# A change to a kernel

A Trainium2 kernel in Tile. Each change is traced through the code before it is run; then its result is given, and at the end why.

## The inputs

From the reference program:

~~~python
D_MODEL = 1024
BATCH = 1
SEQ = 1024
DEPTH = 1
DEC_BATCH = 1
DEC_SEQ = 64
PAST_LEN = 256
CHUNK = 64
N_META = 16
D_MIX = D_MODEL
H_GDN = 4
GDN_DK = 128
GDN_DV = 128
CONV_W = 4
CONV_DIM = H_GDN * (2 * GDN_DK + GDN_DV)
H_MLA = 4
Q_LORA = 384
KV_LORA = 256
DN = 128
DR = 64
DV_MLA = 128
ROPE_BASE = 10000.0
SM_SCALE = (DN + DR) ** -0.5
QB = 128
D_FF = 2816
EPS = 1e-6
L2_EPS = 1e-6
PROJ_SIZES = (CONV_DIM, H_GDN * GDN_DV, H_GDN, H_GDN, Q_LORA, KV_LORA, DR)
N_PROJ = sum(PROJ_SIZES)
kernel_name = 'hymba_gdn_mla_macaron_stream_step'
_drawn_inputs = setup_inputs
def setup_inputs(seed: int = 0) -> dict:
    key = jax.random.key(seed)
    ks = iter(jax.random.split(key, 40))
    f32 = jnp.float32
    nrm = lambda shape, scale: jax.random.normal(next(ks), shape, f32) * scale
    gain = lambda shape: 1.0 + 0.05 * jax.random.normal(next(ks), shape, f32)
    a_log = jnp.log(jax.random.uniform(next(ks), (DEPTH, H_GDN), f32, 1.0, 16.0))
    dt = jnp.exp(jax.random.uniform(next(ks), (DEPTH, H_GDN), f32, np.log(1e-3), np.log(1e-1)))
    dt_bias = dt + jnp.log(-jnp.expm1(-dt))
    return {
        'x_prompt': nrm((BATCH, SEQ, D_MODEL), 1.0),
        'x_sample': nrm((DEC_BATCH, DEC_SEQ, D_MODEL), 1.0),
        'cache_mla_ckv': nrm((DEPTH, DEC_BATCH, N_META + PAST_LEN, KV_LORA), 1.0),
        'cache_mla_krope': nrm((DEPTH, DEC_BATCH, N_META + PAST_LEN, DR), 1.0),
        'state_gdn': nrm((DEPTH, DEC_BATCH, H_GDN, GDN_DK, GDN_DV), GDN_DK ** -0.5),
        'state_conv': nrm((DEPTH, DEC_BATCH, CONV_W - 1, CONV_DIM), 1.0),
        'meta': nrm((N_META, D_MODEL), 1.0),
        'ffn1_norm': gain((DEPTH, D_MODEL)),
        'ffn1_wg': nrm((DEPTH, D_MODEL, D_FF), D_MODEL ** -0.5),
        'ffn1_wu': nrm((DEPTH, D_MODEL, D_FF), D_MODEL ** -0.5),
        'ffn1_wd': nrm((DEPTH, D_FF, D_MODEL), D_FF ** -0.5),
        'mix_norm': gain((DEPTH, D_MODEL)),
        'w_in': nrm((DEPTH, D_MODEL, N_PROJ), D_MODEL ** -0.5),
        'conv_w': nrm((DEPTH, CONV_W, CONV_DIM), CONV_W ** -0.5),
        'a_log': a_log,
        'dt_bias': dt_bias,
        'gdn_norm': gain((DEPTH, GDN_DV)),
        'q_norm': gain((DEPTH, Q_LORA)),
        'kv_norm': gain((DEPTH, KV_LORA)),
        'w_uq': nrm((DEPTH, Q_LORA, H_MLA * (DN + DR)), Q_LORA ** -0.5),
        'w_ukv': nrm((DEPTH, KV_LORA, H_MLA * (DN + DV_MLA)), KV_LORA ** -0.5),
        'w_out': nrm((DEPTH, D_MIX, D_MODEL), D_MIX ** -0.5),
        'ffn2_norm': gain((DEPTH, D_MODEL)),
        'ffn2_wg': nrm((DEPTH, D_MODEL, D_FF), D_MODEL ** -0.5),
        'ffn2_wu': nrm((DEPTH, D_MODEL, D_FF), D_MODEL ** -0.5),
        'ffn2_wd': nrm((DEPTH, D_FF, D_MODEL), D_FF ** -0.5),
        'final_norm': gain((D_MODEL,)),
    }
def setup_inputs(seed=0):
    import zlib
    import numpy as np
    out = dict(_drawn_inputs(seed))
    spreads = {}
    factors = {'gdn_norm': 2.834, 'q_norm': 8.0, 'ffn2_norm': 3.066}
    for name, (base, spread) in spreads.items():
        noise = np.random.default_rng([zlib.crc32(name.encode()), seed]).standard_normal(out[name].shape)
        drawn = base * np.exp(spread * noise) if base else spread * noise
        out[name] = jnp.asarray(drawn.astype(out[name].dtype))
    for name, factor in factors.items():
        out[name] = (out[name] * factor).astype(out[name].dtype)
    return out
~~~

## The kernel

This version passes the check below. Parts that the changes do not touch are left out, as marked.

~~~python
from contextlib import ExitStack
import math
from collections import Counter
import numpy as np
import concourse.bass as bass
import concourse.tile as tile
from concourse import mybir
F32 = mybir.dt.float32
F32R = mybir.dt.float32r
I32 = mybir.dt.int32
AF = mybir.ActivationFunctionType
ALU = mybir.AluOpType
AX = mybir.AxisListType
PSUM = bass.MemoryType.PSUM
DRAM = bass.MemoryType.DRAM
P = 128
DM = 1024
DFF = 2816
NF = DFF // P
NS = 64
NM = 16
NPR = 1024
T_ = NS + NM + NPR
NC = 272
EPS = 1e-6
# ... lines 26 to 29 left out
CH = [(0, 336), (336, 384), (720, 384)]
TT = [(0, 80)] + [(80 + 128 * i, 128) for i in range(8)]
CT = [(0, 1, 2), (3, 4, 5), (6, 7, 8)]
# ... lines 33 to 86 left out
def bank(s):
    return s.ps.tile([P, 512], F32, tag="b", name="bk", bufs=8)
def rsqrt(s, wk, dst, src, n, w, scale, eps, pool=False):
    V, G = s.nc.vector, s.nc.gpsimd
    v = wk.tile([P, w], F32, tag=f"rs_v{w}", name="rs_v", bufs=1)
    r = wk.tile([P, w], F32, tag=f"rs_r{w}", name="rs_r", bufs=1)
    q = wk.tile([P, w], F32, tag=f"rs_q{w}", name="rs_q", bufs=1)
    V.tensor_scalar(v[:n], src, scale, eps, ALU.mult, ALU.add)
    V.tensor_scalar(r[:n].bitcast(I32), v[:n].bitcast(I32), -0.5, 1597463007.0, ALU.mult, ALU.add)
    for i in range(3):
        to = dst if i == 2 else r[:n]
        if pool:
            G.tensor_tensor(q[:n], r[:n], r[:n], ALU.mult)
            G.tensor_tensor(q[:n], q[:n], v[:n], ALU.mult)
            G.tensor_scalar(q[:n], q[:n], -0.5, 1.5, ALU.mult, ALU.add)
            G.tensor_tensor(to, q[:n], r[:n], ALU.mult)
        else:
            V.scalar_tensor_tensor(q[:n], r[:n], -0.5, r[:n], ALU.mult, ALU.mult)
            V.tensor_tensor(q[:n], q[:n], v[:n], ALU.mult)
            V.scalar_tensor_tensor(to, q[:n], 1.5, r[:n], ALU.add, ALU.mult)
def norm_chunk(s, c, X, x, src, free, gain, wk, ready, have=lambda k: lambda: 0.0, mixed=True):
    nc, T = s.nc, s.tasks
    off, w = CH[c]
    V, G = nc.vector, nc.gpsimd
# ... lines 111 to 116 left out
    dg = wk.tile([P, 3, P], F32, tag="dg", name="dg", bufs=CAPS["dg"])
    for gi in range(3):
        V.tensor_scalar(dg[:, gi, :], s.ident, r[:, gi:gi + 1], None, ALU.mult)
    yield "b"
    rb = grab(s)
    for gi, t in enumerate(CT[c]):
        lo, n = TT[t][0] - off, TT[t][1]
# ... lines 124 to 144 left out
def stats(s, c, accs, gain, X, x, wk, ready):
    nc, T = s.nc, s.tasks
    yield 0, "b", lambda: nc.complete(*accs)
    st = grab(s)
    for gi, t in enumerate(CT[c]):
        lo = TT[t][0] - CH[c][0]
# ... lines 151 to 155 left out
def take_in(s, t, src, X, wk, hp, ss, fl, after=(), squares=(), before=()):
    nc, T = s.nc, s.tasks
    c = t // 3
    gi, lo, n = t % 3, TT[t][0] - CH[c][0], TT[t][1]
    yield (0, "xr") + tuple(after)
    T.take("xr")
    pool, tags, size, bufs = (s.wdp, ("wdh", "wdl"), DM, 2) if t % 8 < 4 else (hp, ("hh", "hl"), T_, 3)
    xr = f32(pool.tile([P, size], F32R, tag=tags[t % 2], name="xr", bufs=bufs))[:, :DM]
# ... lines 164 to 175 left out
def take_out(s, c, dst, b, n, h, fl, done):
    nc = s.nc
    if h and c == 0:
        yield 0, fl.wait(0, 1, 2)
# ... lines 180 to 192 left out
def take_norm(s, c, ss, X, x, gain, wk, fl, ready):
    yield 0, fl.wait(*CT[c])
    yield from norm_chunk(s, c, X, x, ss, (), gain, wk, ready, lambda k: fl.wait(*[(t, k // 4) for t in CT[c]]), c > 0)
def final_turn(s, c, h, XG, fl, bs, after=()):
    nc, T = s.nc, s.tasks
    for gi, t in enumerate(CT[c]):
        yield (0, "b", fl.wait(*[("g", c, m) for m in range(4 * h, 4 * h + 4)])) + tuple(after)
        o, n = TT[t]
        lo = o - CH[c][0]
# ... lines 202 to 204 left out
        bs[gi, h] = (b, nc.complete(b))
def final_chunk(s, c, sums, fl, bs, dst, wk, tag, own):
    nc, T = s.nc, s.tasks
    yield 0, "b"
    st = grab(s)
    added = fl.wait(*[("s", c, m) for m in range(1, 8) if m not in own])
    for i, m in enumerate(own + (0,)):
        yield 0, lambda: nc.complete(sums[m]) if m in sums else None, added if not m else lambda: 0.0
        for gi, t in enumerate(CT[c]):
            lo = TT[t][0] - CH[c][0]
# ... lines 215 to 225 left out
    pool, bufs, size, name = s.pools[tag]
    ys = [f32(pool.tile([P, size], F32R, tag=name + g, name="fy", bufs=bufs))[:, :DM] for g in "hl"]
    ys.append(s.wp.tile([P, DM], F32, tag="raw", name="fy", bufs=s.raw_bufs))
    for h in range(2):
        hs = slice(512 * h, 512 * h + 512)
        for gi, t in reversed(list(enumerate(CT[c]))):
# ... lines 232 to 241 left out
    T.free(tag, of=ys[1])
# ... lines 243 to 245 left out
    for dst, src in parts:
        s.nc.sync.dma_start(dst, src)
PASSES = ((0, 0), (0, 1), (1, 0))
def mm3(nc, out, a, b, start, stop):
    for i, (x, y) in enumerate(PASSES):
        nc.tensor.matmul(out, a[x], b[y], start=(start and i == 0), stop=(stop and i == 2))
LATENCY = {"tensor": {"tensor": 0.0, "vector": 0.2, "scalar": 0.2}, "vector": {"vector": 0.13, "scalar": 0.13, "gpsimd": 0.16, "tensor": 0.22},
           "scalar": {"vector": 0.14, "scalar": 0.14, "gpsimd": 0.16, "tensor": 0.24}, "gpsimd": {"vector": 0.08, "scalar": 0.08, "gpsimd": 0.1, "tensor": 0.16}}
class Clock:
    def __init__(self, nc):
        self.nc = nc
        self.at = dict.fromkeys(("tensor", "vector", "scalar", "gpsimd", "sync"), 0.0)
        self.done = {}
        self.used = {}
        self.rings = {}
        self.free = {}
# ... lines 262 to 272 left out
    def lag(self, *tiles):
        return max(0.0, self.complete(*tiles) - self.at["tensor"])
    def complete(self, *tiles):
        return max(self.done[x.tensor.name][0] for x in tiles) + 0.2
    def when(self, have, key):
        def f():
            x = have.get(key)
            return None if x is None else self.complete(*(x if isinstance(x, tuple) else (x,)))
        return f
# ... lines 282 to 330 left out
    def tile(self, shape, dtype, name, tag=None, bufs=1):
        t = self.p.tile(shape, dtype, tag=tag or name, name=name, bufs=bufs)
        self.clock.slot(t, (id(self), tag or name), bufs)
        return t
class Timed:
    def __init__(self, clock, name, eng):
        self.clock, self.name, self.eng = clock, name, eng
# ... lines 338 to 344 left out
class Tasks:
# ... lines 346 to 348 left out
        self.tasks = []
    def add(self, gen, rank):
        i = next((i for i, t in enumerate(self.tasks) if t[0] > rank), len(self.tasks))
        self.tasks.insert(i, [rank, gen, self.clock.at["tensor"], (), ()])
# ... lines 353 to 355 left out
    def free(self, *names, of=None):
        for n in names:
            self.idle[n].append(self.clock.used[of.tensor.name] + 0.2 if of is not None else self.clock.last)
            self.idle[n].sort()
    def ready(self, task):
# ... lines 361 to 396 left out
CAPS = {"sg": 4, "nt": 4, "hf": 2, "h": 3, "wd": 2, "wh": 1, "xr": 8, "ol": 2, "rawh": 1, "dg": 1, "b": 8, "raw": 2, "w": 3, "wz": 1, "wk": 2, "ext": 2, "cv": 2, "u0": 3, "u1": 3, "u2": 3, "zs": 4, "M": 4,
        "hb": 2, "D": 1, "qe": 3, "kt": 3, "bv": 3, "PT": 3, "AT": 2, "Z": 1, "iA": 2, "iB": 2, "X": 2, "Uf": 2, "U": 2, "wT": 2, "us": 2, "on": 1,
        "qt": 2, "tq": 2, "cq": 4, "kn": 2, "att": 5, "pp": 4, "pT0": 3, "pT1": 3, "of": 2}
def grab(s):
    s.tasks.take("b")
    return bank(s)
class Weight:
    def __init__(self, tag, src, a, n, raw="raw"):
        self.tag, self.src, self.a, self.n, self.raw = tag, src, a, n, raw
        self.lo = "vector"
# ... lines 407 to 409 left out
def weights(s, items):
    nc, T = s.nc, s.tasks
    raws = []
    for i, x in enumerate(items):
        while len(raws) < len(items) and (len(raws) < i + 2 or items[len(raws)].raw != "raw"):
# ... lines 415 to 417 left out
            if y.raw == "raw":
                raws.append(s.wp.tile([P, 1024], F32, tag="raw", name="raw", bufs=s.raw_bufs)[:, :y.a * y.n])
            else:
                raws.append(f32(s.fh.tile([P, T_], F32R, tag="hh", name="raw", bufs=CAPS["h"]))[:, :y.a * y.n])
# ... lines 422 to 438 left out
class Flags(dict):
    def add(self, name, t=0.0):
        self[name] = t
    def wait(self, *names):
        return lambda: max(self[n] for n in names) if all(n in self for n in names) else None
# ... lines 444 to 451 left out
def ffn(s, X, xs, W, wk, hp, ready, order, after):
    nc, T = s.nc, s.tasks
    V, A = nc.vector, nc.scalar
    wg, wu, wd = W
    sg, hs, fl = {}, {}, Flags()
# ... lines 457 to 466 left out
    def gated(j, c, b):
        off, w = CH[c]
        yield 0, "hf", lambda: nc.complete(sg[j, c]) if (j, c) in sg else None
        T.take("hf")
        if j not in hs:
            h_tiles(j)
        f = wk.tile([P, 384], F32, tag="hf", name="hf", bufs=CAPS["hf"])
        h, l = [x[:, off:off + w] for x in hs[j]]
        V.tensor_tensor(f[:, :w], b[:, :w], sg[j, c][:, :w], ALU.mult)
        T.free("b", "sg")
        A.copy(h, f[:, :w])
        yield
        V.tensor_tensor(l, f[:, :w], f32(h), ALU.subtract)
        T.free("hf")
        fl.add((j, c), nc.complete(*hs[j]))
    def product(w, c, out, j, last):
        yield 0, "b", split_w(nc, w), ready.wait((c, 0))
        b = grab(s)
        for k in range(8):
            if k:
                yield 0, ready.wait((c, k))
            mm3(nc, b[:, :CH[c][1]], [x[:, k, :] for x in w.w], [x[:, k, :] for x in xs[c]], k == 0, k == 7)
# ... lines 489 to 491 left out
    def passes(bs, ws, movs, first, last):
        for i, (x, y) in enumerate(PASSES):
# ... lines 494 to 497 left out
        bs = [grab(s) for c in range(3)]
# ... lines 499 to 505 left out
    def gu(j, skip=False):
# ... lines 507 to 511 left out
        yield from all_chunks(wu[j], gated, j)
# ... lines 513 to 518 left out
    def down(j):
        for m in range(8):
            yield (0, "b", "b", "b", split_w(nc, wd[j]), split_w(nc, wd[j + 1])) + ((fl.wait(*[(i, c) for i in (j, j + 1) for c in range(3)]),) if not m else ())
# ... lines 522 to 529 left out
    for c in range(3):
        for i, (w, out, j) in enumerate(((wg[0], silu, 0), (wu[0], gated, 0), (wg[1], silu, 1))):
            T.add(product(w, c, out, j, c == 2), 50 + 3 * c + i)
    yield from gu(1, True)
    for j in range(2, NF, 2):
        yield from gu(j)
        yield from down(j - 2)
        if j < NF - 2:
            yield from gu(j + 1)
    j = NF - 2
# ... lines 540 to 542 left out
    for c in order:
        o, w = CH[c]
        yield from product(wg[j + 1], c, silu, j + 1, c == order[-1])
        yield from product(wu[j + 1], c, gated, j + 1, c == order[-1])
        bs = {}
        for i, m in [(i, m) for i in (0, 1) for m in range(4)] + [(i, m) for m in range(4, 8) for i in (0, 1)]:
            if not i:
                yield 0, "b", split_w(nc, wd[j]), fl.wait((j, c))
                bs[m] = grab(s)
            else:
                yield 0, split_w(nc, wd[j + 1]), fl.wait((j + 1, c))
            mm3(nc, bs[m][:, :w], [x[:, m, :] for x in wd[j + i].w], [x[:, o:o + w] for x in hs[j + i]], i == 0, i == 1)
            if i:
# ... lines 556 to 562 stand in the diff
    def __init__(self, px, p):
        self.px, self.p = px, p
        self.h, self.l = {}, {}
    def new(self, k, dtype=F32):
        return self.px.tile([P, 4, F], dtype, tag=f"s{self.p}{k}", name=f"s{self.p}{k}")
    def high(self, nc, i, src, tile=None):
        self.h[i] = tile or self.new(i, F32R)
        nc.scalar.copy(self.h[i], src)
# ... lines 571 to 626 stand in the diff
        for h in (0, 1):
            yield nc.lag(rb), waits(c, h)
            at, dst = src(c, h), raws[2 * i + h]
            for k in range(4):
                V.scalar_tensor_tensor(dst[:, k, :], rb[:, :F], gain[:, 4 * h + k:4 * h + k + 1], at[:, k, :], ALU.mult, ALU.mult)
            if h:
                T.free("b")
            op = (0, 1, 7, 2)[2 * i + h]
# ... lines 635 to 663 stand in the diff
        s.tasks.caps[name] = len(tiles)
        s.tasks.idle[name] = [0.0] * len(tiles)
    def take(self):
        self.s.tasks.take(self.name)
        self.n += 1
        return self.tiles[(self.n - 1) % len(self.tiles)]
def half_loads(s, seq, wg, wu, rings, raw):
    nc = s.nc
    for e, (j, ps) in enumerate(seq):
        for n, w, k in (("rA", wg, 0), ("rL", wu, 0), ("rH", wu, 4)):
            yield 0, n
            t = rings[n].take()
            nc.sync.dma_start(t.rearrange("p (k n) -> p k n", n=P), w[:, k:k + (8 if n == "rA" else 4), j * P:(j + 1) * P])
# ... lines 677 to 683 stand in the diff
            A.copy(h[:, 512 * i:512 * i + 512], x)
        yield nc.lag(h)
        for i, (n, x) in enumerate(zip(names, srcs)):
            o = slice(512 * i, 512 * i + 512)
# ... lines 688 to 695 stand in the diff
            rs = [(raw[e, "rA"], slice(0, 1024))]
            if i:
                yield 0, nc.when(raw, (e, "rL")), nc.when(raw, (e, "rH"))
                rs = [(raw[e, "r" + x], slice(o, o + 512)) for x, o in (("L", 0), ("H", 512))]
            for x, o in rs:
                A.copy(h[:, o], x)
            yield nc.lag(h)
            for x, o in rs:
# ... lines 704 to 734 stand in the diff
        yield nc.lag(h), nc.when(W, (e, "S0"))
        nc.vector.tensor_tensor(l, raw[e, "rH"], f32(h), ALU.subtract)
        W[e, "B1"] = h, l
        T.free("rH")
def plain_steps(s, js, W, x, ready, tmp, hd, done):
    nc, T = s.nc, s.tasks
    V, A = nc.vector, nc.scalar
    hbs = []
    def gated(e, c, bs):
        yield 0, "sg"
        T.take("sg")
        t = tmp.tile([P, 384], F32, tag="sg", name="sg", bufs=CAPS["sg"])[:, :F]
        A.activation(t, bs[0][:, :F], AF.Silu)
        T.free("b")
        yield nc.lag(t), lambda: nc.complete(bs[1]) if len(bs) > 1 else None
        if not c:
            T.take("hb")
            hbs.append(tmp.tile([P, 2 * F], F32, tag="hb", name="hb", bufs=CAPS["hb"]))
        V.tensor_tensor(hbs[e][:, F * c:F * c + F], bs[1][:, :F], t, ALU.mult)
        T.free("b", "sg")
        if c:
            yield nc.lag(hbs[e])
# ... lines 757 to 778 stand in the diff
    last = {"S1": "S", "T0": "T", "A1": "A", "B1": "B"}
    def silu(t, key, fl):
        yield nc.lag(t)
        A.activation(t, t, AF.Silu)
        fl.add(key, nc.complete(t))
    def second(t, u, hb, fl, key):
        yield 0, fl.wait(key)
        V.tensor_tensor(hb[:, F:], t, u, ALU.mult)
        T.free(("sg", "nt")[key[1]], "nt")
        fl.add(("h2", key[1]))
    def first(b, t, hb, fl, p, j):
        yield 0, fl.wait(("g1", p))
        V.tensor_tensor(hb[:, :F], b[:, :F], t, ALU.mult)
        T.free("b", "sg")
        yield 0, fl.wait(("h2", p))
        yield nc.lag(hb)
# ... lines 795 to 801 stand in the diff
                new = name in ("P1", "P5", "P2")
                tag = {"P1": "sg", "P5": "nt", "P6": ("sg", "nt")[p]}.get(name)
                need = ["b"] * new + [tag] * (tag is not None) + ["hb"] * (name == "P7")
                yield (0, *need, ready.wait((p, i)), nc.when(W, (e, op)))
                if new:
                    bs[p, bk] = grab(s)
                b = bs[p, bk]
                w, y = W[e, op], (x[p].h[i], x[p].l[i])
                for k in range(4):
                    for n, (u, v) in enumerate(PASSES):
                        nc.tensor.matmul(b[:, :F], w[u][:, k * P:k * P + P], y[v][:, k, :], start=(new and k + n == 0), stop=(k + n == 5), skip_group_check=not new)
                if tag:
                    T.take(tag)
                    t = sn[p, name] = tmp.tile([P, 384], F32, tag=tag, name="sn", bufs=CAPS[tag])[:, :F]
                    A.copy(t, b[:, :F])
                elif name == "P3":
                    V.tensor_tensor(sn[p, "P6"], b[:, :F], sn[p, "P6"], ALU.add)
                    T.free("b")
                    T.add(silu(sn[p, "P6"], ("g2", p), fl), -1)
                elif name == "P7":
                    V.tensor_tensor(sn[p, "P5"], b[:, :F], sn[p, "P5"], ALU.add)
                    T.take("hb")
                    hbs[p] = tmp.tile([P, 2 * F], F32, tag="hb", name="hb", bufs=CAPS["hb"])
                    T.add(second(sn[p, "P6"], sn[p, "P5"], hbs[p], fl, ("g2", p)), -1)
                elif name == "P2":
                    V.tensor_tensor(sn[p, "P1"], b[:, :F], sn[p, "P1"], ALU.add)
# ... lines 828 to 835 left out
def down_loads(s, wd, slots, W):
    nc, T = s.nc, s.tasks
    raws = []
    def load(j):
        yield 0, "raw"
        T.take("raw")
        raws.append(s.wp.tile([P, 1024], F32, tag="raw", name="raw", bufs=s.raw_bufs))
        nc.sync.dma_start(raws[-1], wd[j * P:(j + 1) * P, :])
    yield from load(0)
    for j in range(NF):
        if j + 1 < NF:
            yield from load(j + 1)
        name, tiles = slots[j]
# ... lines 849 to 851 left out
        nc.scalar.copy(h, raws[j])
        yield nc.lag(h)
        nc.vector.tensor_tensor(l, raws[j], f32(h), ALU.subtract)
        W[j] = tuple(t.rearrange("p (k n) -> p k n", n=P) for t in (h, l))
        T.free("raw")
def inner_loads(s, hd, raw, slots, done, hs):
    nc, T = s.nc, s.tasks
    raws = []
    def load(g):
        yield 0, "ir", done.wait(*[(2 * g + i, p) for i in (0, 1) for p in (0, 1)])
        T.take("ir")
        raws.append(raw(g))
        for i in (0, 1):
            nc.sync.dma_start(raws[g][:, i, :], hd[2 * g + i])
    yield from load(0)
    for g in range(NF // 2):
        if g + 1 < NF // 2:
            yield from load(g + 1)
        name, tiles = slots(g)
# ... lines 871 to 873 left out
        for i in (0, 1):
            nc.scalar.copy(h[:, i, :], raws[g][:, i, :])
            yield nc.lag(h)
            nc.vector.tensor_tensor(l[:, i, :], raws[g][:, i, :], f32(h[:, i, :]), ALU.subtract)
# ... lines 878 to 880 left out
def down(s, R, x4, W, hs, free, last_group, after):
    nc, T = s.nc, s.tasks
# ... lines 883 to 890 left out
    def ready(j):
# ... lines 892 to 913 left out
def start(ctx, tc, cst, vecs, raw_bufs=2, w_bufs=3):
# ... lines 915 to 919 left out
    s.tasks = Tasks(nc, CAPS)
    s.pc = ctx.enter_context(tc.tile_pool(name="const", bufs=1))
    s.wp = ctx.enter_context(Pool(nc, tc.tile_pool(name="wp", bufs=1)))
    s.ps = ctx.enter_context(Pool(nc, tc.tile_pool(name="ps", bufs=8, space=PSUM)))
    s.dram = ctx.enter_context(tc.tile_pool(name="dram", bufs=1, space=DRAM))
    s.ident = s.pc.tile([P, P], F32, name="ident")
    s.ones = s.pc.tile([P, P], F32, name="ones")
    nc.vector.memset(s.ones, 1.0)
    s.vec = s.pc.tile([P, P], F32, name="vec")
    s.at = {}
    r = 0
    for name, ap in vecs:
        s.at[name] = s.vec[:, r:r + ap.shape[0]]
        r += ap.shape[0]
    return s
def start2(s, cst, vecs, wk):
    nc, T = s.nc, s.tasks
# ... lines 937 to 939 left out
    at = 0
# ... lines 941 to 957 left out
    nc, T = s.nc, s.tasks
# ... lines 959 to 975 left out
    nc, T = s.nc, s.tasks
# ... lines 977 to 989 left out
    nc, T = s.nc, s.tasks
# ... lines 991 to 1019 left out
def proj_gates(s, xs, ws, wk, ready):
    nc, T = s.nc, s.tasks
    for t in range(9):
        c = t // 3
        lo, n = TT[t][0] - CH[c][0], TT[t][1]
        for k in range(8):
            if k:
                yield 0, ready.wait((c, k)), split_w(nc, ws[k // 2])
            else:
                yield 0, "b", ready.wait((c, k)), split_w(nc, ws[0])
# ... lines 1030 to 1034 left out
def gate_tile(s, t, n, b, wk):
    nc, T = s.nc, s.tasks
# ... lines 1037 to 1053 left out
    lo = TT[t][0] - CH[t // 3][0]
# ... lines 1055 to 1057 left out
def rope(s, wk, dst, src, t, n, a):
# ... lines 1059 to 1062 left out
    lo, hi = dst[:, :, 0:32], dst[:, :, 32:64]
# ... lines 1064 to 1071 left out
def gates(s, wk, a_log, dt_bias):
    nc, T = s.nc, s.tasks
    gp = s.gp
    V, A = nc.vector, nc.scalar
    def tmp(n, shape=(P, 9, 4)):
        return wk.tile(list(shape), F32, name=n)
    def keep(n, shape=(P, 9, 4)):
        return gp.tile(list(shape), F32, name=n)
# ... lines 1080 to 1118 left out
    fl = lambda ap: ap.rearrange("p a b -> p (a b)")
# ... lines 1120 to 1150 left out
    nc, T = s.nc, s.tasks
# ... lines 1152 to 1177 left out
    nc, T = s.nc, s.tasks
    V = nc.vector
# ... lines 1180 to 1186 left out
        V.tensor_copy(e[:, 0:3], s.at["state"].rearrange("p (r j) -> p r j", r=3)[:, :, j])
# ... lines 1188 to 1238 left out
def gdn_group(s, h, c, got, M, state, wk, outs):
    nc, T = s.nc, s.tasks
    V, G, A = nc.vector, nc.gpsimd, nc.scalar
    off, w = CH[c]
    cst = s.cst
    lo = [TT[t][0] - off for t in CT[c]]
    take, free = T.take, T.free
# ... lines 1246 to 1249 left out
        return wk.tile(list(shape), dt, tag=tag, name=f"{name}g{h}{c}", bufs=bufs)
# ... lines 1251 to 1253 left out
    fl = lambda ap: ap.rearrange("p a b -> p (a b)")
# ... lines 1255 to 1268 left out
    src = s.rows.rearrange("(k r) b -> k r b", k=3)[:, r:r + 3, :].rearrange("k a b -> k (a b)")
# ... lines 1270 to 1351 left out
    bs, qs, sd = tl("bs", [P, 3], bufs=2), tl("qs", [P, 3], bufs=5), tl("sd", [P, 4], bufs=4)
# ... lines 1353 to 1371 left out
    def expand(name, src, tag):
        dst = hold(name, tag=tag)
# ... lines 1374 to 1415 left out
    if c == 0:
        take("M")
        M.append(s.hp.tile([P, P], F32, tag="M", name="M0", bufs=CAPS["M"]))
# ... lines 1419 to 1470 left out
    ss, sq = tl("oss", [P, 3], bufs=4), tl("usq", [P, P])
# ... lines 1472 to 1480 left out
    on = hold("on")
# ... lines 1482 to 1489 left out
    of = fl(tl("of", tag="on"))
# ... lines 1491 to 1497 left out
def store(s, dst, src, tag=None):
# ... lines 1499 to 1501 left out
        s.tasks.free(tag, of=src)
def pair(pool, name, shape, bufs=1):
    return tuple(pool.tile(list(shape), F32R, tag=f"{name}{i}", name=f"{name}{i}", bufs=bufs) for i in "hl")
def put(s, parts, done=None):
    nc = s.nc
    for dst, src, scale in parts:
# ... lines 1508 to 1512 left out
    for dst, src, scale in parts:
# ... lines 1514 to 1521 left out
    nc, T = s.nc, s.tasks
# ... lines 1523 to 1536 left out
def latent_tile(s, wk, t, n, b, gkv, outs):
    nc, T = s.nc, s.tasks
    yield 0, "tq"
    T.take("tq")
    ss = wk.tile([P, 1], F32, tag="ss", name="ss", bufs=3)
# ... lines 1542 to 1552 left out
    for r0, nr, seq, o0 in rows_out(t):
# ... lines 1554 to 1561 left out
def mla_queries(s, pr, q3, wk, ws, cqs, fl):
    nc, T = s.nc, s.tasks
# ... lines 1564 to 1568 left out
    for c in range(3):
        off, w = CH[c]
        for t in CT[c]:
            o, n = TT[t]
            lo = o - off
            yield 0, "b", "qt", split_w(nc, wr), fl.wait((c, 0))
            b = grab(s)
            for k in range(3):
                if k:
                    yield 0, fl.wait((c, k))
# ... lines 1579 to 1590 left out
    nc, T = s.nc, s.tasks
# ... lines 1592 to 1599 left out
def query_split(s, c, k, tk, tag, cqs, fl):
    nc, T = s.nc, s.tasks
# ... lines 1602 to 1604 left out
    yield nc.lag(tk), "cq", fl.wait("pool")
    T.take("cq")
    cqs[c, k] = [x[:, :CH[c][1]] for x in pair(s.mw1, "cq", [P, 384], CAPS["cq"])]
    hi, lo = cqs[c, k]
# ... lines 1609 to 1611 left out
    T.free(tag, of=tk)
    s.loads_left -= 1
    fl.add((c, k), nc.complete(lo))
def query_rope(s, wk, t, b):
    nc, T = s.nc, s.tasks
# ... lines 1617 to 1632 left out
    lo = s.qr[64:P, :, o:o + n]
# ... lines 1634 to 1645 left out
    nc, T = s.nc, s.tasks
# ... lines 1647 to 1677 left out
    nc, T = s.nc, s.tasks
# ... lines 1679 to 1702 left out
    nc, T = s.nc, s.tasks
# ... lines 1704 to 1716 left out
def mla_attend(s, wk, h, t, kv, fl):
    nc, T = s.nc, s.tasks
    V = nc.vector
    take, free = T.take, T.free
    o, n = TT[t]
    pieces = []
# ... lines 1723 to 1738 left out
    yield (0, "pp", "att") + ("b",) * nb + (fl.wait(*want),)
    take("pp", "att")
    wk = wk()
# ... lines 1742 to 1799 left out
    def fetch(i0, b):
        ks = keys[i0:i0 + 4]
        copy = V.tensor_copy if (i0 // 4) % 2 else nc.scalar.copy
# ... lines 1803 to 1832 left out
    of = s.w2.tile([P, 384], F32, tag="of", name="mof", bufs=2)[:, :P]
# ... lines 1834 to 1848 left out
def gdn_tasks(s, got, state_gdn, wk, outs):
    for h in range(H):
        M = []
        for c in range(3):
            s.tasks.add(gdn_group(s, h, c, got[h], M, state_gdn[h], wk, outs), 1 + 3 * h + c)
def out_in(s, c, x, ready, pool, tag, pause=0):
    nc, T = s.nc, s.tasks
    for k in range(8):
        yield pause, s.o_done.wait((c, k)), tag
# ... lines 1858 to 1861 left out
def out_split(s, c, k, o, tag, XH, XL, ready):
# ... lines 1863 to 1868 left out
    ready.add((c, k), nc.complete(XL))
    s.tasks.free(tag, of=o)
# ... lines 1871 to 1873 left out
def out_proj(s, cs, xs, ws, ready, evac, cond):
    nc, T = s.nc, s.tasks
    for m in range(8):
        yield (0, split_w(nc, ws[m]), cond) + ("b",) * len(cs)
        bs = [grab(s) for c in cs]
        for k in range(8):
            if k:
                yield 0, ready.wait(*[(c, k) for c in cs])
            else:
                yield 0, ready.wait(*[(c, 0) for c in cs])
            for i, (x, y) in enumerate(PASSES):
# ... lines 1885 to 1890 left out
def layer_kernel(tc, cst, x_prompt, x_sample, cache_mla_ckv, cache_mla_krope, state_gdn, state_conv, meta,
# ... lines 1892 to 1898 left out
    vecs = [
        ("f1", rows(ffn1_norm)), ("mix", rows(mix_norm)), ("f2", rows(ffn2_norm)), ("fin", rows(final_norm[None, :])), ("qn", rows(q_norm)),
        ("gdn", rows(gdn_norm)), ("conv", conv_w.rearrange("o i (j p) -> (o i j) p", p=P)), ("state", state_conv.rearrange("o b r (j p) -> (o b r j) p", p=P))]
    def x_rows(t):
        if t == 0:
            return [(0, NS, x_sample[0]), (NS, NM, meta)]
        return [(0, P, x_prompt[0, P * (t - 1):P * t, :])]
    def y_rows(t):
        if t == 0:
            return [(0, NS, y_sample[0])]
        return [(0, P, y_prompt[0, P * (t - 1):P * t, :])]
    with ExitStack() as ctx:
        ctx.enter_context(tc.manual_schedule(engines={ET.PE, ET.DVE, ET.Activation, ET.Pool, ET.SP}))
        s = start(ctx, tc, cst, vecs)
        nc, T = s.nc, s.tasks
        def pool(name, side="left"):
            return Pool(nc, tc.tile_pool(name=name, bufs=1, side=side, reuse_waits="tile"))
        class Stack:
            def __init__(self, side):
                self.side, self.open = side, []
            def __call__(self, name):
                self.open.append(pool(name, self.side))
# ... lines 1921 to 1925 left out
        x1 = [s.dram.tile([P, 8, w], F32, name=f"x1_{c}") for c, (_, w) in enumerate(CH)]
        s.oT = [s.dram.tile([P, 8, w], F32, name=f"oT_{c}") for c, (_, w) in enumerate(CH)]
        s.cq = [s.dram.tile([P, 3, w], F32, name=f"cq{c}") for c, (_, w) in enumerate(CH)]
# ... lines 1929 to 1935 left out
        wx, stg, wk = left("wx"), left("stg"), left("tmp")
        x01 = [Halves(right("xs0"), 0), Halves(left("xs1"), 1)]
# ... lines 1938 to 1940 left out
        s.att_left = dict.fromkeys(range(H), 9)
        s.o_left = {(c, h): 3 for c in range(3) for h in range(H)}
        s.o_done, state = Flags(), Flags()
        s.mixing = state.wait("mixing")
        got = {h: {} for h in range(H)}
        s.waste = x01[0].new(13).rearrange("p k t -> p (k t)")[:, :DM]
# ... lines 1947 to 1955 stand in the diff
        def half_of(c, h):
# ... lines 1957 to 1979 stand in the diff
            return nc.lag(x0)
        def raw_of(p):
            if p:
# ... lines 1983 to 1992 stand in the diff
        rings = {n: Ring(s, n, ts) for n, ts in (("A", [wps[2], wps[0]]), ("S", [wps[1]]), ("T", [(wxs[1], wxs[2])]), ("B", [(wxs[0][:, :512], wxs[0][:, 512:])]),
                                                 ("rA", [wxs[3]]), ("rL", [raws[1][:, :512]]), ("rH", [raws[1][:, 512:], raws[0][:, 512:]]), ("rT", [raws[0][:, :512]]))}
        raw, W1, Wd, hs, done = {}, {}, {}, {}, Flags()
        E = len(seq)
        assert E % 2
        def of_w():
# ... lines 1999 to 2002 left out
        slots = [("d" + x, kinds[x]) for x in "wwxwywxwywxwywxwywwwxy"]
        for j, n in enumerate("ASTAB"):
            slots[j] = (n, slots[j][1])
        for n, k in (("dw", 0), ("dx", 0), ("dy", 0), ("ir", 2), ("is", 1), ("ix", 0)):
# ... lines 2007 to 2011 left out
        def pairs(t):
            return t.rearrange("p k t -> p (k t)")[:, :2 * T_].rearrange("p (i t) -> p i t", i=2)
# ... lines 2014 to 2017 left out
        def first_pair_done():
            right.close(1)
            px = state_px[0] = right("xpA")
            T.add(inner_loads(s, hd, lambda g: pairs(big(px, ("XH1", "XL1")[g % 2], CH[1][1], F32)), inner_slots, done, hs), -2)
            for x in "HL":
                t = pairs(big(px, f"X{x}0", CH[0][1], F32))
                for i in (0, 1):
                    nc.sync.dma_start(t[:, i, :], x0[len(x4)])
                    x4.append(t[:, i, :])
        def inner_slots(g):
            if g % 2:
                return "ix", lambda: [pairs(big(state_px[0], f"X{x}0", CH[0][1], F32R)) for x in "HL"]
            return "is", lambda: [pairs(stg.tile([P, 8, F], F32R, tag=f"st{i}", name=f"st{i}")) for i in (0, 1)]
        T.add(half_loads(s, seq, *[w[0].rearrange("(k p) n -> p k n", p=P) for w in (ffn1_wg, ffn1_wu)], rings, raw), -2)
        T.add(half_weights(s, seq, rings, raw, W1), -2)
        T.add(last_weights(s, seq, rings, raw, W1), -2)
        def downs():
            T.take("raw", "raw", "w", "w", "w")
            yield 0, lambda: 0.0 if (E - 1, "T1") in W1 else None
            T.free("raw")
            yield from down_loads(s, ffn1_wd[0], slots, Wd)
        def to_down():
            yield 0, lambda: 0.0 if (E - 1, "B1") in W1 else None
# ... lines 2041 to 2051 left out
        def after1(c, m, b):
            accs.setdefault(c, [])
            def then():
                nc.sync.dma_start(x1[c], X[c])
                state.add(("x1", c))
                T.add(stats(s, c, accs[c], s.at["mix"], X[c], xs[c], wk, n2), -1)
            return resid(s, c, m, b, X[c], accs[c], wk, then, 0.5)
        X = []
        def last_group():
            split_tiles(state_px[0], (0, 1))
            T.free("w", "w", "w")
            T.add(weights(s, wa + sum(wh, []) + wl + wq), -2)
# ... lines 2064 to 2071 stand in the diff
            R = pR.tile([P, 8, T_], F32, name="R")
            s.pools["wh"] = (pR, 1, 784, "wh")
            X.extend(R[:, :, o:o + w] for o, w in CH)
            for m in range(4, 8):
                nc.sync.dma_start(R[:, m, :], x0[m])
            yield from down(s, R, x4, Wd, hs, freed, last_group, after1)
            yield from proj_gates(s, xs, wa, wk, n2)
            for h in range(H):
                yield from head_proj(s, xs, wh[h], h, got[h])
            yield 0, lambda: 0.0 if s.rows is not None else None
# ... lines 2082 to 2088 left out
            s.q3 = s.mq.tile([P, 3, T_], F32R, tag="q3", name="q3")
# ... lines 2090 to 2098 left out
            state.add("attend")
            fl.add("q")
            fl.add("mw3")
        def mix():
            yield 0, lambda: 0.0 if s.gates_left == 0 else None, state.wait(*[("x1", c) for c in range(3)]), n2.wait(*[(c, 7) for c in range(3)])
# ... lines 2104 to 2109 left out
            state.add("mixing")
# ... lines 2111 to 2113 left out
        fl, kv = Flags(), {}
        def latents():
# ... lines 2116 to 2128 left out
            for i in (3, 0, 1, 2):
                tiles = range(3 * i, 3 * i + 3)
                yield 0, fl.wait(*[("c", t) for t in tiles])
# ... lines 2132 to 2139 left out
            state.add("keys")
# ... lines 2141 to 2149 left out
        acc2, sums, bs = {}, {}, {c: {} for c in range(3)}
# ... lines 2151 to 2161 left out
        def squares0():
            yield 0, state.wait("out", *[("o", 0, m) for m in range(8)]), "sg", "sg"
# ... lines 2164 to 2170 left out
        def after2(c, m, b):
# ... lines 2172 to 2178 left out
            def then():
                last = c == order2[-1]
                T.add(final_chunk(s, c, sums[c], fin, bs[c], y_rows, s.fw2, "h" if c == order2[1] else "w", own), -1)
                if not last:
                    for h in range(2):
                        T.add(final_turn(s, c, h, XG, fin, bs[c], (fin.wait(("r", c)),)), 20)
# ... lines 2185 to 2189 left out
        def flow2():
            yield 0, state.wait("keys", "attend"), s.o_done.wait((0, 0), (0, 1), (0, 2), (0, 3))
# ... lines 2192 to 2199 left out
            yield 0, state.wait("out")
            yield from out_proj(s, (1, 2), s.xs2, wo[1], oin, after_o, lambda: 0.0)
            yield from ffn(s, s.X2, s.xs2, W2, s.fw2, s.fh2, n3, order2, after2)
        def after_attention():
# ... lines 2204 to 2211 left out
            for c in (1, 2):
                s.xs2.append(tuple(s.px2.tile([P, 8, CH[c][1]], F32R, name=f"X{x}{c}") for x in "HL"))
                s.X2.append(pX.tile([P, 8, CH[c][1]], F32, name=f"X{c}"))
# ... lines 2215 to 2235 left out
def kernel(**inputs):
# ... lines 2237 to 2240 left out
    for name, a in [("constants", constants())] + [(n, inputs[n]) for n in _INS]:
        a = np.ascontiguousarray(a)
        arrays[f"in_{name}_dram"] = a
        args.append(nc.dram_tensor(f"in_{name}_dram", a.shape, mybir.dt.from_np(a.dtype), kind="ExternalInput").ap())
    for i, shape in enumerate(_OUTS):
        args.append(nc.dram_tensor(f"out_{i}_dram", shape, F32, kind="ExternalOutput").ap())
# ... lines 2247 to 2250 left out
~~~

## The check

Each version is built for the chip and then run in the instruction-level simulator with its race detector on. The run must end, and the outputs must be finite and agree with the reference within bounds. A version can fail by a data race, a semaphore race, a deadlock, NaN or inf, wrong values, a read of memory that it has not written, or a refusal by the build. The simulator fills memory that was never written with NaN and refuses most reads of bytes that still belong to an earlier tile. Tile gives a tile its slot at its first write; tiles of one tag take their slots in the order in which the code first writes them, while other ready work may be reordered; a deadlock over slots is found when the kernel is built. The race detector takes semaphore waits and drains, with what follows from them, as order. Queue order serves between TensorE's matmuls and transposes, except in the row-tile case below; on another engine it does not order a compute instruction's write after an earlier compute instruction's read, whatever the distance. It also counts as data races, when nothing orders them, two engines on one PSUM bank and 32-partition quadrant, reads included; two matmuls from different row tiles of one tiling mode into one bank and quadrant; and two Pool instructions in which different Q7 cores both read or both write the same 16 partitions, the cores being counted from each operand's start partition. A wait on an engine's compute instruction covers its earlier compute instructions. Most reads of SBUF or PSUM bytes last written under another tensor's name are refused, padding included.

## Change 1, to the kernel above

~~~diff
--- before.py
+++ after.py
@@ -556,7 +556,9 @@
                 T.add(after(c, m, bs[m]), -1)
     T.free("wd", "wd", "h", "h")
 F = 276
-FT = [(0, 92), (92, 92), (184, 92)]
+NPL = 5
+def pieces(c):
+    return [(t, max(TT[t][0], F * c), min(sum(TT[t]), F * c + F)) for t in (2 * c, 2 * c + 1, 2 * c + 2)]
 STEPS = (("P1", "A0", 0, "B"), ("P5", "S0", 3, "D"), ("P6", "S1", 4, "B"), ("P3", "T1", 2, "D"),
          ("P7", "T0", 5, "B"), ("P2", "A1", 1, "E"), ("P4", "B1", 6, "B"))
 class Halves:
@@ -571,56 +573,59 @@
     def low(self, eng, i, src, tile=None):
         self.l[i] = tile or self.new(7 + i, F32R)
         eng.tensor_tensor(self.l[i], src, f32(self.h[i]), ALU.subtract)
-def in_rows(s, c, gi, src, xr, dst, ss, fl, rank, before=(), after=()):
-    nc, T = s.nc, s.tasks
-    lo, n = FT[gi]
+def in_rows(s, t, src, xr, dst, ss, fl, rank, before=(), after=()):
+    nc, T = s.nc, s.tasks
+    o, n = TT[t]
     yield (0, *before)
     xr = xr().rearrange("p k t -> p (k t)")[:, :DM]
     for r0, nr, ap in src:
         nc.sync.dma_start(xr[r0:r0 + nr], ap)
     yield (nc.lag(xr), *after)
     def squares(out):
-        nc.scalar.activation(out[:n], xr[:n], AF.Square, accum_out=ss[:n, 3 * (c % 2) + gi:3 * (c % 2) + gi + 1])
-        fl.add((c, gi), nc.complete(ss))
-    if c < 2:
+        nc.scalar.activation(out[:n], xr[:n], AF.Square, accum_out=ss[:n, t:t + 1])
+        fl.add(t, nc.complete(ss))
+    if t < 5:
         squares(s.waste)
     for h in range(2):
         yield 0, "b"
         b = grab(s)
         for k in range(4):
             nc.tensor.transpose(b[:, k * P:k * P + n], xr[:n, (4 * h + k) * P:(4 * h + k + 1) * P], s.ident[:n, :n])
-        T.add(in_out(s, dst(h)[:, :, lo:lo + n], b, n, h, lambda h=h: fl.add((c, gi, h))), rank)
-    if c > 1:
+        to = [(dst(c, h)[:, :, lo - F * c:hi - F * c], lo - o, hi - o) for c in range(4) for i, lo, hi in pieces(c) if i == t]
+        T.add(in_out(s, to, b, h, lambda h=h: fl.add((t, h))), rank)
+    if t > 4:
         yield
         squares(xr)
-    fl.add(("xr", c, gi))
-def in_out(s, dst, b, n, h, done):
+    fl.add(("xr", t))
+def in_out(s, to, b, h, done):
     nc = s.nc
-    (nc.scalar.copy if h else nc.vector.tensor_copy)(dst, b.rearrange("p (k t) -> p k t", k=4)[:, :, :n])
+    for dst, lo, hi in to:
+        (nc.scalar.copy if h else nc.vector.tensor_copy)(dst, b.rearrange("p (k t) -> p k t", k=4)[:, :, lo:hi])
     s.tasks.free("b")
     done()
     return
     yield
-def norm_pair(s, p, ss, src, x, raw, more, gain, wk, waits, ready, spill):
-    nc, T = s.nc, s.tasks
-    V, G = nc.vector, nc.gpsimd
+def norm_pair(s, p, ss, src, x, raw, more, gain, wk, waits, ready, spill, free):
+    nc, T = s.nc, s.tasks
+    V = nc.vector
     raws = None
-    def low(eng, i, src, tile=None):
-        x.low(eng, i, src, tile)
+    def low(i, src, tile=None):
+        x.low(V, i, src, tile)
         ready.add((p, i), nc.complete(x.l[i]))
     for i in (0, 1):
         c = 2 * p + i
         yield 0, waits(c), ready.wait((0, 6)) if p else lambda: 0.0
         r = wk.tile([P, 3], F32, tag="r3", name="r3", bufs=2)
-        rsqrt(s, wk, r, ss[:, 3 * i:3 * i + 3], P, 3, 1.0 / DM, EPS)
+        rsqrt(s, wk, r, ss[:, 2 * c:2 * c + 3], P, 3, 1.0 / DM, EPS)
         yield "b"
         dg = wk.tile([P, 3, P], F32, tag="dg", name="dg", bufs=1)
         for gi in range(3):
             V.tensor_scalar(dg[:, gi, :], s.ident, r[:, gi:gi + 1], None, ALU.mult)
         yield nc.lag(dg)
         rb = grab(s)
-        for gi, (lo, n) in enumerate(FT):
-            nc.tensor.matmul(rb[:, lo:lo + n], s.ones, dg[:, gi, :n], start=True, stop=True)
+        for gi, (t, lo, hi) in enumerate(pieces(c)):
+            o, n = TT[t]
+            nc.tensor.matmul(rb[:, lo - F * c:hi - F * c], s.ones[:n], dg[:n, gi, lo - o:hi - o], start=True, stop=True)
         if p:
             yield spill(c)
         raws = raws or raw()
@@ -635,29 +640,28 @@
             if op < 7 or more:
                 x.high(nc, op, dst, more and op == 7 and more(0))
                 yield nc.lag(dst)
-                low(G if p and h else V, op, dst, more and op == 7 and more(1))
+                low(op, dst, more and op == 7 and more(1))
         if not p:
             spill(c)
     B11, B21, B12, B22 = raws
-    X3, X4 = x.new(13), x.new(5)
+    X3, X4 = x.new(4), x.new(5)
     V.tensor_tensor(X3, B12, B11, ALU.subtract)
     x.high(nc, 3, X3)
-    G.tensor_tensor(X4, B22, X3, ALU.subtract)
-    V.tensor_tensor(B11, B22, B12, ALU.subtract)
-    G.tensor_tensor(B12, B21, X4, ALU.subtract)
     yield nc.lag(X3)
-    low(V, 3, X3)
+    V.tensor_tensor(X4, B22, X3, ALU.subtract)
+    low(3, X3)
+    x.high(nc, 4, X4)
     yield nc.lag(X4)
-    x.high(nc, 4, X4)
-    yield
-    low(V, 4, X4)
-    yield nc.lag(B12)
-    x.high(nc, 5, B11)
-    yield
-    low(V, 5, B11)
-    x.high(nc, 6, B12)
-    yield
-    low(V, 6, B12)
+    V.tensor_tensor(B12, B22, B12, ALU.subtract)
+    V.tensor_tensor(B11, B21, X4, ALU.subtract)
+    low(4, X4)
+    x.high(nc, 5, B12)
+    yield nc.lag(x.h[5])
+    low(5, B12)
+    yield 0, free
+    x.high(nc, 6, B11)
+    yield nc.lag(x.h[6])
+    low(6, B11)
 class Ring:
     def __init__(self, s, name, tiles):
         self.s, self.name, self.tiles, self.n = s, name, tiles, 0
@@ -677,7 +681,7 @@
             raw[e, n] = t
 def half_weights(s, seq, rings, raw, W):
     nc, T = s.nc, s.tasks
-    V, G, A = nc.vector, nc.gpsimd, nc.scalar
+    V, A = nc.vector, nc.scalar
     def split(names, srcs, dst, raws):
         h, l = dst
         for i, (n, x) in enumerate(zip(names, srcs)):
@@ -688,8 +692,8 @@
             V.tensor_tensor(l[:, o], x, f32(h[:, o]), ALU.subtract)
             W[e, n] = h[:, o], l[:, o]
         T.free(*raws)
-    for e in (0, 1):
-        to = rings["ST"[e]]
+    for e in range(NPL):
+        to = rings["TS"[e % 2]]
         yield 0, to.name, nc.when(raw, (e, "rA"))
         for i, n in enumerate("AB"):
             h, l = (rings["A"] if n == "A" else to).take()
@@ -704,31 +708,31 @@
                 V.tensor_tensor(l[:, o], x, f32(h[:, o]), ALU.subtract)
             W[e, n] = h, l
             T.free(*(("rL", "rH") if i else ("rA",)))
-    for e in range(2, len(seq)):
+    for e in range(NPL, len(seq)):
         yield 0, "rT", nc.when(raw, (e, "rA")), nc.when(raw, (e, "rL"))
         a0, a1 = [raw[e, "rA"][:, o:o + 512] for o in (0, 512)]
         b0 = raw[e, "rL"]
         t0 = rings["rT"].take()
-        G.tensor_tensor(t0, a0, b0, ALU.subtract)
+        V.tensor_tensor(t0, a0, b0, ALU.subtract)
         yield 0, "A"
         ah, al = rings["A"].take()
         A.copy(ah, raw[e, "rA"])
         yield nc.lag(ah), nc.when(raw, (e, "rH"))
         b1 = raw[e, "rH"]
-        G.tensor_tensor(b0, b0, b1, ALU.add)
+        V.tensor_tensor(b0, b0, b1, ALU.add)
         V.tensor_tensor(al, raw[e, "rA"], f32(ah), ALU.subtract)
         for i in (0, 1):
             W[e, f"A{i}"] = ah[:, 512 * i:512 * i + 512], al[:, 512 * i:512 * i + 512]
         yield nc.lag(al, b0)
-        G.tensor_tensor(a0, b0, a0, ALU.subtract)
+        V.tensor_tensor(a0, b0, a0, ALU.subtract)
         yield nc.lag(a0), "S"
         yield from split(("S0", "S1"), (b0, a0), rings["S"].take(), ("rL",))
-        G.tensor_tensor(a1, a1, a0, ALU.subtract)
+        V.tensor_tensor(a1, a1, a0, ALU.subtract)
         yield nc.lag(a1), "T"
         yield from split(("T0", "T1"), (t0, a1), rings["T"].take(), ("rT", "rA"))
 def last_weights(s, seq, rings, raw, W):
     nc, T = s.nc, s.tasks
-    for e in range(2, len(seq)):
+    for e in range(NPL, len(seq)):
         yield 0, "B", nc.when(raw, (e, "rH"))
         h, l = rings["B"].take()
         nc.scalar.copy(h, raw[e, "rH"])
@@ -757,22 +761,21 @@
             nc.sync.dma_start(hd[js[e]][:, :2 * F], hbs[e])
             T.free("hb", of=hbs[e])
             done.add((js[e], 0), nc.complete(hbs[e]) + 3.0)
-    for c in (0, 1):
-        for e in (0, 1):
-            bs = []
-            for n in "AB":
-                yield 0, "b", nc.when(W, (e, n))
-                b = grab(s)
-                for k in range(8):
-                    op = (0, 1, 7, 2)[2 * c + k // 4]
-                    if k % 4 == 0:
-                        yield 0, ready.wait((0, op))
-                    mm3(nc, b[:, :F], [w[:, k * P:k * P + P] for w in W[e, n]], (x.h[op][:, k % 4, :], x.l[op][:, k % 4, :]), k == 0, k == 7)
-                bs.append(b)
-                if n == "A":
-                    T.add(gated(e, c, bs), -1)
-            if c:
-                T.free("A", "ST"[e])
+    for c, e in [(0, 0), (0, 1), (1, 0), (1, 1)] + [(c, e) for e in range(2, NPL) for c in (0, 1)]:
+        bs = []
+        for n in "AB":
+            yield 0, "b", nc.when(W, (e, n))
+            b = grab(s)
+            for k in range(8):
+                op = (0, 1, 7, 2)[2 * c + k // 4]
+                if k % 4 == 0:
+                    yield 0, ready.wait((0, op))
+                mm3(nc, b[:, :F], [w[:, k * P:k * P + P] for w in W[e, n]], (x.h[op][:, k % 4, :], x.l[op][:, k % 4, :]), k == 0, k == 7)
+            bs.append(b)
+            if n == "A":
+                T.add(gated(e, c, bs), -1)
+        if c:
+            T.free("A", "TS"[e % 2])
 def half_steps(s, seq, W, x, ready, tmp, hd, done, hooks):
     nc, T = s.nc, s.tasks
     V, A = nc.vector, nc.scalar
@@ -795,7 +798,7 @@
         nc.sync.dma_start(hd[j][:, 2 * F * p:2 * F * p + 2 * F], hb)
         T.free("hb", of=hb)
         done.add((j, p), nc.complete(hb) + 3.0)
-    for e, (j, ps) in list(enumerate(seq))[2:]:
+    for e, (j, ps) in list(enumerate(seq))[NPL:]:
         bs, sn, hbs, fl = {}, {}, {}, Flags()
         for name, op, i, bk in STEPS:
             for p in ps:
@@ -1947,9 +1950,8 @@
         nc.scalar.activation(s.waste[:, 0:1], s.ones[:, 0:1], AF.Silu)
         n1, tin = Flags(), Flags()
         stage = [stg.tile([P, 8, F], F32, tag=f"st{c}", name=f"st{c}") for c in (0, 1)]
-        ss = [wk.tile([P, 6], F32, name=f"ss{p}") for p in (0, 1)]
-        for x in ss:
-            nc.vector.memset(x, 1.0)
+        ss = wk.tile([P, 9], F32, name="ss")
+        nc.vector.memset(ss, 1.0)
         x0 = s.dram.tile([8, P, T_], F32, name="x0")
         hd = [s.dram.tile([P, T_], F32, name=f"hd{j}") for j in range(NF)]
         staged = {}
@@ -1957,23 +1959,14 @@
             if c < 2:
                 return stage[c][:, 4 * h:4 * h + 4, :]
             if (c, h) not in staged:
-                staged[c, h] = x01[1].new({(2, 0): 9, (2, 1): 10, (3, 0): 12, (3, 1): 13}[c, h])
+                staged[c, h] = x01[1].new({(2, 0): 9, (2, 1): 10, (3, 0): 12, (3, 1): 4}[c, h])
             return staged[c, h]
-        def rows_of(o, n):
-            out = []
-            for a, b, ap in ((0, NS, x_sample[0]), (NS, NS + NM, meta), (NS + NM, T_, x_prompt[0])):
-                lo, hi = max(a, o), min(b, o + n)
-                if lo < hi:
-                    out.append((lo - o, hi - lo, ap[lo - a:hi - a, :]))
-            return out
-        xr = [2, 3, 4, 5, 6, 8, 11]
-        for c in range(4):
-            for gi, (o, n) in enumerate(FT):
-                i = 3 * c + gi
-                T.add(in_rows(s, c, gi, rows_of(F * c + o, n), lambda i=i: x01[1].new(xr[i % 7]), lambda h, c=c: half_of(c, h), ss[c // 2], tin, -4 if c < 2 else 8,
-                              (tin.wait(("xr", (i - 7) // 3, (i - 7) % 3)),) if i > 6 else (), (n1.wait((0, 0)),) if c > 1 else ()), -3 if c < 1 else -1.5 if c < 2 else 10 + i)
+        xr = [0, 1, 2, 3, 5, 8, 11]
+        for t in range(9):
+            T.add(in_rows(s, t, x_rows(t), lambda t=t: x01[1].new(xr[t % 7]), half_of, ss, tin, -4 if t < 5 else 8,
+                          (tin.wait(("xr", t - 7)),) if t > 6 else (), (n1.wait((0, 0)),) if t > 4 else ()), -3 if t < 3 else -1.5 if t < 5 else 10 + t)
         def there(c, h=None):
-            return tin.wait(*[(c, gi) if h is None else (c, gi, h) for gi in range(3)])
+            return tin.wait(*[t if h is None else (t, h) for t, lo, hi in pieces(c)])
         def spill(c):
             for h in (0, 1):
                 nc.sync.dma_start(x0[4 * h:4 * h + 4, :, F * c:F * c + F].rearrange("k p t -> p k t"), half_of(c, h))
@@ -1983,10 +1976,10 @@
                 return [stage[c][:, 4 * h:4 * h + 4, :] for c in (0, 1) for h in (0, 1)]
             return x01[0].new(6), x01[0].new(11), x01[1].new(7), x01[0].new(12)
         for p in (0, 1):
-            T.add(norm_pair(s, p, ss[p], half_of, x01[p], lambda p=p: raw_of(p), None if p else lambda i: x01[1].new(i, F32R), s.at["f1"], wk, there, n1, spill), 5 + p)
+            T.add(norm_pair(s, p, ss, half_of, x01[p], lambda p=p: raw_of(p), None if p else lambda i: x01[1].new((6, 13)[i], F32R), s.at["f1"], wk, there, n1, spill, state.wait("plain") if p else lambda: 0.0), 5 + p)
         T.add(warm_up(s, lambda: (0, 0) in n1), 1e9)
         T.add(start2(s, cst, vecs, wk), -4)
-        seq = [(j, [0]) for j in range(7)] + [(j, [1]) for j in range(7)] + [(j, [0, 1]) for j in range(7, NF - 2)] + [(j, [p]) for p in (0, 1) for j in (NF - 2, NF - 1)]
+        seq = [(j, [0]) for j in range(NPL)] + [(j, [0, 1]) for j in range(NPL, NF)] + [(j, [1]) for j in range(NPL)]
         wps = [tuple(s.wp.tile([P, 1024], F32R, tag=t, name=t, bufs=3) for t in ("wh", "wl")) for i in range(3)]
         raws = [s.wp.tile([P, 1024], F32, tag="raw", name="raw", bufs=s.raw_bufs) for i in range(2)]
         wxs = [wx.tile([P, 1024], F32R if i < 3 else F32, tag=f"wx{i}", name=f"wx{i}") for i in range(4)]
@@ -2064,8 +2057,9 @@
         def freed(g):
             return ["d" + "wwxwywxwywxwywxwywwwxy"[j] for j in (g, g + 1)] + ["ix" if g // 2 % 2 else "is"]
         def flow():
-            yield from plain_steps(s, (0, 1), W1, x01[0], n1, wk, hd, done)
-            yield from half_steps(s, seq, W1, x01, n1, wk, hd, done, {E - 3: first_pair_done})
+            yield from plain_steps(s, range(NPL), W1, x01[0], n1, wk, hd, done)
+            state.add("plain")
+            yield from half_steps(s, seq, W1, x01, n1, wk, hd, done, {E - NPL - 1: first_pair_done})
             left.close(1)
             split_tiles(right("xp2"), (2,))
             pR = left("R")
~~~

### Trace

1. The diff in order:
   - `FT` goes; `NPL = 5` and `pieces(c)` come in.
   - `in_rows` works per row tile `t` (statistics in `ss[:n, t:t+1]`), and `in_out` copies one bank to several targets.
   - `norm_pair` takes `free`, reads `ss[:, 2c:2c+3]`, uses K = n in the `rb` matmuls, moves `X3` from `x.new(13)` to `x.new(4)`, drops GpSimd, and exchanges the roles of `B11` and `B12` for operands 5 and 6.
   - The second loop of `half_weights` and the loop of `last_weights` start at `NPL`; `half_weights` uses "TS" and moves Pool work to Vector.
   - `plain_steps` runs five j; `half_steps` starts at `NPL`.
   - `ss` becomes one [P, 9] tile. Staging for (3,1) moves from slot 13 to 4, and the `xr` slots become 0,1,2,3,5,8,11.
   - The extra pair for operand 7 moves from slots 0,1 to 6,13 of `x01[1]`.
   - `seq`, the "plain" flag and the hook index change.

2. Do the pieces cover the tokens?
   - F = 276 and 4·276 = 1104.
   - c=0: t0 0–80, t1 80–208, t2 208–276.
   - c=1: t2 276–336, t3 336–464, t4 464–552.
   - c=2: t4 552–592, t5 592–720, t6 720–828.
   - c=3: t6 828–848, t7 848–976, t8 976–1104.
   
   There is no gap. The `ss` columns 2c..2c+2 match t, and the last slice 6:9 fits [P, 9].

3. Is the `rb` matmul still right? For t2 in c=0, `dg[:128, 2, 0:68]` against `s.ones[:128]` gives column sums of a diagonal, which are r. For t0, n = 80, and the diagonal entries 0..79 all lie in the 80 rows. The output is columns 0..79 of one bank. Groups with `start=True` clear bits only, and their columns are disjoint, so nothing accumulated is lost.

4. `in_rows`, first, middle and last trip:
   - t=0: the transpose writes `b[:, k*128 : k*128+80]`, and `in_out` reads 0:80 of each.
   - t=4: two targets, `lo-o` 0:88 for c=1 and 88:128 for c=2.
   - t=8: `xr[1]`, waiting for ("xr", 1).
   
   The flag (t, h) is added after both copies. `there(c, h)` waits for all three t of the chunk. The rows of `ss` beyond 80 in column 0 hold the memset's 1.0, so no unwritten value is read.

5. Weight counts. `seq` has 5 + 17 + 5 = 27 entries, and `assert E % 2` holds. The plain trips are e = 0..4 with "TS"[e % 2], giving T, S, T, S, T, and `half_weights` takes the same rings in the same order. Each e frees "A" and that ring once, at c = 1. The hook sits at E - NPL - 1 = 21, the last two-pair entry; the five [1] entries occupy 22..26. These counts close.

6. Operand 7 of pair 0. Its halves stand in `x01[1]` slots 6 and 13. Pair 1 writes slot 6 in `x.high(nc, 6, ...)` after `yield 0, free`, with `free` = `state.wait("plain")`, added after `plain_steps`. Its readers are therefore issued before the new tile's write.

7. Tail of `norm_pair`, p = 0. `raw_of(0)` returns `x01[0].new(6), x01[0].new(11), x01[1].new(7), x01[0].new(12)`, unpacked as `B11, B21, B12, B22`. `Halves.new` makes the tag `f"s{self.p}{k}"` with one slot. Hence B11 = s06, B21 = s011, B12 = s17, B22 = s012; X3 = s04 and X4 = s05. Does each new tile find its slot already finished with?
   - `x.high(3)`: s03 is fresh.
   - `low(3)`: s010 is fresh.
   - `x.high(4)`: s04 held X3, whose last reader `low(3, X3)` comes earlier.
   - `low(4)`: s011 held B21, last read by `V.tensor_tensor(B11, B21, X4, ...)` before it.
   - `x.high(5)`: s05 held X4, last read by `low(4, X4)`.
   - `low(5)`: s012 held B22, last read in forming B12.

8. Then comes `x.high(nc, 6, B11)`. With `tile` None it runs `self.h[i] = tile or self.new(i, F32R)`, a new tile of tag s06, followed by `nc.scalar.copy(self.h[i], src)` with `src` = B11, which also occupies s06. Is B11 finished with before that first write? This copy reads it, and `low(6, B11)` reads it again afterwards in `eng.tensor_tensor(self.l[i], src, f32(self.h[i]), ...)`. The slot of B11 is released only when all its accessors are done. One of them is the copy that asks for the slot, and another is a later subtraction that needs that copy's result.

9. Could the slots differ from this? The `return` line of `raw_of` is context in the diff and unchanged. In the old order `x.high(nc, 5, B11)` and `low(V, 5, B11)` came first, and `x.high(nc, 6, B12)` read s17 while taking s06, so B11 was already dead. The exchange of B11 and B12 removed exactly that. The `Pool.tile` wrapper has `bufs=1` by default, and `Halves.new` passes none, so there is no second slot. `more` gives an explicit tile only for operand 7.

10. Is pair 1 affected? Its raws are `stage` tiles in another pool, so its `x.high(6)` meets only the operand 7 tile. Slot s14 held the staging for (3,1), whose last reads (the spill and the scaling) precede X3. The fault belongs to pair 0 only.

11. Remaining places. The Vector replacements of GpSimd work are ordinary SBUF `tensor_tensor` forms. `a0` = b0 − a0 in place has the same element order in source and result. `s.waste` in s013 is taken over by `low(6)`, and its printed uses lie in the early squares.

12. Weighing: the only fault found is the wait of step 8, and it holds on every schedule. The first write of the new s06 tile requires B11's release, while B11's release requires that same copy and the subtraction behind it. A slot cycle of this kind is found when the kernel is built, before any value is computed. The forecast is a deadlock.

Verdict before the run: it deadlocks (chance of passing: 5 in 100).

### Result

The version deadlocked.

~~~text
DeadlockException: Deadlock detected!
Tile s06_698 (needed by I-699, InstTensorCopy from kernel.py::341) is waiting for a slot of tag 's06' (without tag= or offset=, a tile's tag is its name) of pool 'xs0' (bufs=1); all of that tag's slots are held by s06_315.
If the tiles on a line above must be live at the same time, raise bufs= for their tag or give some of them another tag.
  line 2241, in kernel: with tile.TileContext(nc) as tc:
~~~

## Trying a fix

Step 8 found this. The message's `s06_315` is `B11`, and `s06_698`, needed by I-699, is operand 6's high tile, in pool `xs0` with `bufs=1`. Operand 6's source must lie outside s06. Exchanging the two homes in `raw_of` keeps the new arithmetic order.

~~~diff
--- before.py
+++ after.py
@@ -1975,5 +1975,5 @@
             if p:
                 return [stage[c][:, 4 * h:4 * h + 4, :] for c in (0, 1) for h in (0, 1)]
-            return x01[0].new(6), x01[0].new(11), x01[1].new(7), x01[0].new(12)
+            return x01[1].new(7), x01[0].new(11), x01[0].new(6), x01[0].new(12)
         for p in (0, 1):
             T.add(norm_pair(s, p, ss, half_of, x01[p], lambda p=p: raw_of(p), None if p else lambda i: x01[1].new((6, 13)[i], F32R), s.at["f1"], wk, there, n1, spill, state.wait("plain") if p else lambda: 0.0), 5 + p)
~~~

`B12` now holds s06 and is last read by `low(5, B12)`, before `x.high(nc, 6, B11)` takes that slot. `B11` lies in s17, which pair 1 reuses only in `low(0)`, after waiting for `ready` (0, 6). No tile is added. The remaining risk is a hidden slot cycle between the row tiles in `xr` slots 0 and 1 and pair 1's operands, since t = 7 and 8 must be finished first. A pass is likely. Chance of passing: 85 in 100.

The patched version passed the check.

The patched version passed, which confirms the cause and shows that no slot cycle behind it stopped the build, the `xr` doubt of the forecast included; it was not run on a chip. The patch cures the fault: it adds no tile and no wait, and gives up no part of the change. The printed lines show no other place to mend.

## Why change 1 failed

The deciding rule comes from the message: with one slot, two tiles of a tag cannot be live together, so no reader of the old tile may be the new tile's first write or depend on it. Before the change, operand 6's source lay in another pool and `B11` had had its last read in `low(V, 5, B11)`. The exchange of roles left `raw_of` as it was.

On a chip. The build stops while the instructions are being ordered, so no program exists and nothing reaches a chip.

The trace in hindsight. Steps 7 to 9 decided it, and they hold: the tags and single slots of the scratch tiles, the copy that reads the tile whose slot it asks for, and the exchanged roles. Step 11 is inexact in placing every printed use of `s.waste` in the early squares: `nc.scalar.activation(s.waste[:, 0:1], s.ones[:, 0:1], AF.Silu)` is one more. It comes earlier still, so nothing turns on it.

The recounts hold too: 4·276 = 1104; 5 + 17 + 5 = 27; 27 − 5 − 1 = 21. The patched version passed with pair 1, operand 7, the rings and the Vector replacements as the change has them, so the doubts about them are settled for the check.

To carry over. When a change swaps which scratch tile feeds which result in a scheme of one-slot tags, check for every new tile that no access to the old tile of its tag is the new tile's first write or waits for it. Its source, and whatever its later readers also read, are the places to look first.
